# A change to a kernel

A Trainium2 kernel in Tile. Each change is traced through the code before it is run; then its result is given, and at the end why.

## The inputs

From the reference program:

~~~python
D_MODEL = 1024
BATCH = 1
SEQ = 512
DEPTH = 1
DEC_BATCH = 1
DEC_SEQ = 256
PAST_LEN = 128
N_HEADS = 8
QK_NOPE = 64
QK_ROPE = 32
V_HEAD = 64
Q_LORA = 384
KV_LORA = 256
ATTN_WIDTH = N_HEADS * V_HEAD
ROPE_THETA = 10000.0
Q_BLOCK = 128
ATTN_SCALE = (QK_NOPE + QK_ROPE) ** -0.5
CONV_CH = D_MODEL - ATTN_WIDTH
CONV_K = 31
CONV_PAD = (CONV_K - 1) // 2
IN_WIDTH = Q_LORA + KV_LORA + QK_ROPE + 2 * CONV_CH
MIX_WIDTH = ATTN_WIDTH + CONV_CH
D_FF = -(-8 * D_MODEL // (3 * 256)) * 256
EPS = 1e-6
kernel_name = "hymba_mla_conformer_encoder"
_first_inputs = setup_inputs
_narrow_inputs = setup_inputs
~~~

The reference program's inputs, by name, type and shape:

~~~text
x_prompt: float32 [1, 512, 1024]
x_sample: float32 [1, 256, 1024]
norm1_g: float32 [1, 1024]
w_in: float32 [1, 1024, 1696]
q_norm_g: float32 [1, 384]
w_uq: float32 [1, 384, 768]
kv_norm_g: float32 [1, 256]
w_ukv: float32 [1, 256, 1024]
dw_w: float32 [1, 31, 512]
dw_b: float32 [1, 512]
conv_ln_g: float32 [1, 512]
conv_ln_b: float32 [1, 512]
attn_out_g: float32 [1, 512]
conv_out_g: float32 [1, 512]
w_out: float32 [1, 1024, 1024]
norm2_g: float32 [1, 1024]
w_gate: float32 [1, 1024, 2816]
w_up: float32 [1, 1024, 2816]
w_down: float32 [1, 2816, 1024]
final_g: float32 [1024]
~~~

## The kernel

This version passes the check below. Parts that the changes do not touch are left out, as marked.

~~~python
import math
from contextlib import ExitStack
import numpy as np
import concourse.bass as bass
import concourse.tile as tile
from concourse import mybir
from concourse.masks import make_identity
from concourse._compat import with_exitstack
F32 = mybir.dt.float32
F32R = mybir.dt.float32r
BF16 = mybir.dt.bfloat16
AF = mybir.ActivationFunctionType
ALU = mybir.AluOpType
AX = mybir.AxisListType
PSUM = bass.MemoryType.PSUM
D = 1024
S0, S1 = 512, 256
T = S0 + S1
NB = T // 128
H, DN, DR, DV = 8, 64, 32, 64
DQ = DN + DR
QL, KL = 384, 256
CC = 512
KW = 31
PAD = 15
FF = 2816
NF = FF // 128
EPS = 1e-6
SCALE = DQ ** -0.5
C_G1, C_QG, C_KG, C_DW, C_DB, C_LG, C_LB, C_OG, C_COS, C_SIN = 0, 8, 11, 13, 137, 141, 145, 149, 157, 253
C_N = 349
RATE = {"A": 0.6, "B": 1.4, "C": 0.5, "D": 1.0, "S": 1.0, "F": 1.2}
SAMPLE_RATE = 0.2
TAPW = 4
# ... lines 35 to 51 left out
):
    nc = tc.nc
    ACT, DVE, POOL, PE = nc.scalar, nc.vector, nc.gpsimd, nc.tensor
    def pool(name, bufs=1, side="left", space=None, reuse="pool"):
        if space is None:
            cm = tc.tile_pool(name=name, bufs=bufs, side=side, reuse_waits=reuse)
        else:
            cm = tc.tile_pool(name=name, bufs=bufs, space=space, side=side, reuse_waits=reuse)
        es = ExitStack()
        p = es.enter_context(cm)
        return p, es.close
    cpool = ctx.enter_context(tc.tile_pool(name="cpool", bufs=1))
    small = ctx.enter_context(tc.tile_pool(name="small", bufs=4))
    stg = ctx.enter_context(tc.tile_pool(name="stg", bufs=4))
    arena = ctx.enter_context(tc.tile_pool(name="arena", bufs=1))
    dram = ctx.enter_context(tc.tile_pool(name="dram", bufs=1, space=bass.MemoryType.DRAM))
    NSA = 4608
    uid = [0]
    def nm(s):
        uid[0] += 1
        return f"{s}_{uid[0]}"
    def region(tag, cols, dtype):
        return arena.tile([128, cols], dtype, tag=tag, name=nm(tag))
    ra_ = region("ra", 12288, F32R)
    sas = [region(f"sa{i}", NSA, F32R) for i in range(2)]
    def load(src, cols):
        t = stg.tile([128, 1024], F32, tag="st", name=nm("st"))
        nc.sync.dma_start(t[:, :cols], src)
        return t
    last_act = [None]
    def split(dst_hi, dst_lo, src, scale=None):
        if scale is None:
            last_act[0] = ACT.copy(dst_hi, src)
            DVE.tensor_sub(dst_lo, src, dst_hi.bitcast(F32))
        else:
            ACT.activation(dst_hi, src, AF.Copy, scale=scale)
            DVE.scalar_tensor_tensor(dst_lo, src, scale, dst_hi.bitcast(F32), ALU.mult, ALU.subtract)
    def wsplit(wp, src, cols, scales=None):
        t = load(src, cols)
        hi, lo = wp(cols), wp(cols)
        if scales is None:
            split(hi, lo, t[:, :cols])
        else:
            n = cols // len(scales)
            for i, sc in enumerate(scales):
                sl = slice(i * n, (i + 1) * n)
                split(hi[:, sl], lo[:, sl], t[:, sl], sc)
        return hi, lo
    ident = cpool.tile([128, 128], F32, name="ident")
    make_identity(nc, ident)
    ones = cpool.tile([128, 128], F32, name="ones")
    DVE.memset(ones, 1.0)
    mhalf = cpool.tile([128, 8], F32, name="mhalf")
    DVE.memset(mhalf, -0.5)
    g1 = cpool.tile([128, 8], F32, name="g1")
    nc.scalar.dma_start(g1, cst[:, C_G1 : C_G1 + 8])
    c = cpool.tile([128, C_N], F32, name="c")
    r1 = cpool.tile([128, NB], F32, name="r1")
    r1sq = cpool.tile([128, NB], F32, name="r1sq")
    rsum = cpool.tile([128, NB, H], F32, name="rsum")
    asum = cpool.tile([128, NB, H], F32, name="asum")
    ngmx = cpool.tile([128, NB, H], F32, name="ngmx")
    fq = cpool.tile([128, NB], F32, name="fq")
    fms = cpool.tile([128, 2 * NB], F32, name="fms")
    def rpow(ms, scale, n, tag):
        v = small.tile([128, n], F32, tag=tag + "v", name=nm("v"))
        POOL.tensor_scalar(v, ms, scale, EPS, ALU.mult, ALU.add)
        r = small.tile([128, n], F32, tag=tag + "r", name=nm("r"))
        POOL.tensor_tensor(r, v, mhalf[:, :n], op=ALU.pow)
        return r
    SEQ = ((0, S0), (S0, S1))
    SB = ((0, 4), (4, 2))
    def rtiles(parts=128):
        at = {(0, 0): 0, (0, 1): 4096, (1, 0): 8192, (1, 1): 10240}
        return [
            [
                ra_[:parts, at[s, w] : at[s, w] + 8 * SEQ[s][1]].rearrange("p (k n) -> p k n", k=8)
                for w in range(2)
            ]
            for s in range(2)
        ]
    def sa(off, cols):
        i = off // NSA
        return sas[i][:, off - i * NSA : off - i * NSA + cols]
# ... lines 136 to 140 left out
    def wab(cols=1024):
        i = wturn[0] % 12
        wturn[0] += 1
        if i < 8:
            return sa(i // 4 * NSA + i % 4 * 1024, cols)
        return wab2.tile([128, cols], F32R, tag="w", name=nm("w"))
# ... lines 147 to 149 left out
    acc = [[accp.tile([128, n], F32, tag=f"acc{s}{i}", name=f"acc{s}{i}") for i in range(4)] for s, (_, n) in enumerate(SEQ)]
    u = [
        [up.tile([128, n + 2 * PAD], F32, tag=f"u{s}", name=f"u{s}{i}", bufs=4) for i in range(4)]
# ... lines 153 to 159 left out
    def conv_chunk(i, j):
        return wsplit(wab, wconv[i, j], 1024)
    ss = small.tile([128, NB], F32, tag="ss", name="ss")
    xr = [xrp.tile([128, D], F32, tag="xr", name=nm("xr"), bufs=2) for _ in range(NB)]
# ... lines 164 to 170 left out
    t0 = stg.tile([128, 1024], F32, tag="st", name=nm("st"))
# ... lines 172 to 191 left out
    rb = ta.tile([128, T], F32, name="rb")
    def build_rb():
        v1 = small.tile([128, NB], F32, tag="v1", name="v1")
        DVE.tensor_scalar(v1, ss, 1.0, EPS, ALU.mult, ALU.add)
        POOL.tensor_tensor(r1, v1, mhalf[:, :NB], op=ALU.pow)
        DVE.tensor_mul(r1sq, r1, r1)
        pr = [psA.tile([128, 512], F32, tag="p", name=nm("prb")) for _ in range(2)]
        for b in range(NB):
            dg = ta.tile([128, 128], F32, tag="dg", name=nm("dg"), bufs=3)
            DVE.tensor_scalar_mul(dg, ident, r1[:, b : b + 1])
            PE.matmul(pr[b // 4][:, (b % 4) * 128 : (b % 4 + 1) * 128], ones, dg, start=True, stop=True)
        for s, (o, n) in enumerate(SEQ):
            ACT.activation(rb[:, o : o + n], pr[s][:, :n], AF.Copy, scale=0.5)
    def conv_taps(i, s):
        w = lambda j: c[:, C_DW + i * KW + j : C_DW + i * KW + j + 1]
        n = SEQ[s][1]
        a, us = acc[s][i], u[s][i]
        ACT.activation(a, us[:, :n], AF.Identity, bias=c[:, C_DB + i : C_DB + i + 1], scale=w(0))
        for j in range(1, KW):
            yield n / 512, lambda j=j: DVE.scalar_tensor_tensor(a, us[:, j : j + n], w(j), a, ALU.mult, ALU.add)
    taps = [[], []]
    def next_tap(s):
        while taps[s]:
            g = taps[s].pop(0)
            nxt = next(g, None)
            if nxt is not None:
                taps[s].insert(min(TAPW - 1, len(taps[s])), g)
                return nxt
        return None
    pace = {"rate": 0.0, "due": 0.0, "s": SAMPLE_RATE}
    def tap_some(t):
        pace["due"] += t * (pace["rate"] if taps[0] else pace["rate"] * pace["s"])
        while pace["due"] > 0:
            nxt = next_tap(0) or next_tap(1)
            if nxt is None:
                pace["due"] = 0.0
                return
            cost, issue = nxt
            pace["due"] -= cost
            issue()
    def tap_all(s):
        while True:
            nxt = next_tap(s)
            if nxt is None:
                return
            nxt[1]()
    def pinned(ins):
        if pin[0]:
            tc.keep_in_program_order(ins)
    pin = [False]
    def mm(out, lhsT, rhs, start, stop):
        pinned(PE.matmul(out, lhsT, rhs, start=start, stop=stop))
        n = rhs.shape[-1]
        tap_some(n / 2400 * (4 if rhs.dtype == F32 else 1))
    pcs = {}
    pace["rate"] = RATE["A"]
    def glu(i):
        for s, (o, n) in enumerate(SEQ):
            t1 = ta.tile([128, 512], F32, tag="t1", name=nm("t1"), bufs=2)
            t2 = ta.tile([128, 512], F32, tag="t2", name=nm("t2"), bufs=2)
            DVE.tensor_mul(t1[:, :n], pcs[i][1][s], rb[:, o : o + n])
            ACT.activation(t1[:, :n], t1[:, :n], AF.Tanh)
            DVE.tensor_mul(t2[:, :n], pcs[i][0][s], rb[:, o : o + n])
            DVE.scalar_tensor_tensor(
                u[s][i][:, PAD : PAD + n], t1[:, :n], 1.0, t2[:, :n], ALU.add, ALU.mult
            )
            taps[s].append(conv_taps(i, s))
    WTN = [960] * 4 + [768] * 2
    wt_ch = []
    def wt_load():
        j = len(wt_ch)
        wt_ch.append(wsplit(wab, wtm[:, j * 960 : j * 960 + WTN[j]], WTN[j]))
    for i in range(4):
        pp = [psA.tile([128, 512], F32, tag="p", name=nm("pc")) for _ in range(3)]
# ... lines 266 to 291 left out
    def ring(p):
        return lambda cols: p.tile([128, cols], F32R, tag="w", name=nm("w"))
# ... lines 294 to 296 left out
    def wkv_load():
        kk = len(wkv)
        wkv.append(wsplit(ring(wkvp), wukv[:, kk, :], 1024, [c[:, C_KG + kk : C_KG + kk + 1]]))
    cq = [[cTp.tile([128, 3, n], F32R, name=f"cq{s}{w}") for w in range(2)] for s, (_, n) in enumerate(SEQ)]
    ck = [[cTp.tile([128, 2, n], F32R, name=f"ck{s}{w}") for w in range(2)] for s, (_, n) in enumerate(SEQ)]
    krope = cTp.tile([128, NB, DQ], F32, name="krope")
    POOL.memset(krope[:, :, :DN], 0.0)
    def rope(dst, src, b, n, tp):
        cs = c[:, None, C_COS + b * 16 : C_COS + (b + 1) * 16].to_broadcast([128, 2 * n, 16])
        sn = c[:, None, C_SIN + b * 16 : C_SIN + (b + 1) * 16].to_broadcast([128, 2 * n, 16])
        if tp is None:
            t_ = stg.tile([128, 1024], F32, tag="st", name=nm("st"))
# ... lines 309 to 312 left out
        else:
            tcs = tp.tile([128, n, 2, 16], F32, tag=f"rc{n}", name=nm("rc"), bufs=2)
            tsn = tp.tile([128, n, 2, 16], F32, tag=f"rs{n}", name=nm("rs"), bufs=2)
# ... lines 316 to 324 left out
    def loc(b):
        s = b // 4
        return s, slice((b % 4) * 128, (b % 4 + 1) * 128)
    def tm_mm(b, hook=None):
        pq = psA.tile([128, 512], F32, tag="p", name=nm("pq"))
        pt = psA.tile([128, 512], F32, tag="p", name=nm("pt"))
# ... lines 331 to 341 left out
        ms = small.tile([128, 2], F32, tag="ms", name=nm("ms"))
        scr = tb_.tile([128, QL], BF16, tag="scr", name=nm("scr"), bufs=1)
        zq = tb_.tile([128, QL], F32, tag="zq", name=nm("zq"), bufs=2)
        zk = tb_.tile([128, KL], F32, tag="zk", name=nm("zk"), bufs=2)
        kr = tb_.tile([128, DR], F32, tag="kr", name=nm("kr"), bufs=2)
# ... lines 347 to 351 left out
        fk = small.tile([128, 1], F32, tag="fk", name=nm("fk"))
# ... lines 353 to 357 left out
    def tm_tr(b):
        zq, zk = zs.pop(b)
        s, bs = loc(b)
        p1 = psA.tile([128, 512], F32, tag="p", name=nm("ptq"))
        p2 = psA.tile([128, 512], F32, tag="p", name=nm("ptk"))
        for k in range(2):
            PE.transpose(p2[:, k * 128 : (k + 1) * 128], zk[:, k * 128 : (k + 1) * 128], ident)
        for k in range(3):
            PE.transpose(p1[:, k * 128 : (k + 1) * 128], zq[:, k * 128 : (k + 1) * 128], ident)
        split(ck[s][0][:, :, bs], ck[s][1][:, :, bs], p2[:, :256].rearrange("p (k n) -> p k n", k=2))
        split(cq[s][0][:, :, bs], cq[s][1][:, :, bs], p1[:, :384].rearrange("p (k n) -> p k n", k=3))
    for b in range(NB):
        tm_mm(b, (lambda: glu(3)) if b == 0 else None)
        if b == 0:
            ta_close()
# ... lines 373 to 379 left out
    def kr_up(s):
        b0, nb = SB[s]
        n = SEQ[s][1]
        pk = psA.tile([128, 512], F32, tag="p", name=nm("pkr"))
        for b in range(nb):
            PE.transpose(pk[:DQ, b * 128 : (b + 1) * 128], krope[:, b0 + b, :], ident)
        kh, kl = kT[s][0][DN:DQ], kT[s][1][DN:DQ]
        ACT.copy(kh[:, 0, :], pk[DN:DQ, :n])
        DVE.tensor_sub(kl[:, 0, :], pk[DN:DQ, :n], kh[:, 0, :].bitcast(F32))
    def kr_copy(s, h):
        if h < H:
            for t in kT[s]:
                ACT.copy(t[DN:DQ, h, :], t[DN:DQ, 0, :].bitcast(F32))
    def q_up(b):
        s, bs = loc(b)
        pp = [psA.tile([128, 512], F32, tag="p", name=nm("pqu")) for _ in range(2)]
# ... lines 396 to 406 left out
    def q_rope(b):
        qr = qt[b].rearrange("p (h d) -> p h d", h=H)[:, :, DN:]
        rope(qr, qr, b, H, None)
    def v_up(b):
        s, bs = loc(b)
        pv = psA.tile([128, 512], F32, tag="p", name=nm("pv"))
        for kk in range(2):
            for x, w in ((0, 0), (0, 1), (1, 0)):
                mm(
                    pv, ck[s][x][:, kk, bs], wkv[kk][w][:, 512:1024],
                    start=(kk == 0 and x == 0 and w == 0), stop=(kk == 1 and x == 1),
                )
        ACT.copy(vt[b], pv)
    def k_up(p, s):
        n = SEQ[s][1]
        pp = psA.tile([128, 512], F32, tag="p", name=nm("pku"))
# ... lines 423 to 438 left out
    def wqt(cols):
        qturn[0] += 1
        return sa(4608 + (qturn[0] - 1) * 768, cols)
    vt = [vp.tile([128, H * DV], F32, tag=f"v{b}", name=f"vt{b}") for b in range(NB)]
# ... lines 443 to 471 left out
    TAGS = {
# ... lines 473 to 478 left out
    def pst(kind, name):
        ch = TAGS[kind]
        p, tag, bufs = ch[turn[kind] % len(ch)]
        turn[kind] += 1
        return p.tile([128, 512], F32, tag=tag, name=nm(name), bufs=bufs)
    attnT = [atp.tile([128, 4, n], F32, name=f"attnT{s}") for s, (_, n) in enumerate(SEQ)]
    rc = cpool.tile([128, NB], F32, name="rc")
    ra = cpool.tile([128, NB], F32, name="ra")
    def acc_cols(s, i, b=None):
        return acc[s][i] if b is None else acc[s][i][:, b * 128 : (b + 1) * 128]
    cz = {}
    def conv_ln(b):
        s = b // 4
        pt = pst("l", "pcl")
        for i in range(4):
            pinned(PE.transpose(pt[:, i * 128 : (i + 1) * 128], acc_cols(s, i, b % 4), ident))
        bst = small.tile([128, 6], F32, tag="bst", name=nm("bst"))
        mv = small.tile([128, 2], F32, tag="mv", name=nm("mv"))
        DVE.bn_stats(bst, pt)
        DVE.bn_aggr(mv, bst)
        rs = rpow(mv[:, 1:2], 1.0, 1, "ln")
        nmr = small.tile([128, 1], F32, tag="nmr", name=nm("nmr"))
        POOL.tensor_scalar(nmr, mv[:, 0:1], rs, -1.0, ALU.mult, ALU.mult)
        z = up.tile([128, CC], F32, tag="u0", name=nm("z"), bufs=4)
        ACT.activation(z, pt, AF.Identity, bias=nmr, scale=rs)
        cz[b] = z
    prcs = {}
    def conv_act1(s, i):
        b0, nb = SB[s]
        n = SEQ[s][1]
        pt = pst("l", "pca")
        for b in range(nb):
            pinned(PE.transpose(pt[:, b * 128 : (b + 1) * 128], cz[b0 + b][:, i * 128 : (i + 1) * 128], ident))
        if s == 0:
            yt = tmp.tile([128, 512], F32, tag="th", name=nm("yt"), bufs=3)
            th = tmp.tile([128, 512], F32, tag="th", name=nm("th"), bufs=3)
        else:
            h = slice(i % 2 * 256, i % 2 * 256 + 256)
            if i == 0:
                prcs["y"] = tmp.tile([128, 512], F32, tag="th", name=nm("yt"), bufs=3)
            if i % 2 == 0:
                prcs["h"] = tmp.tile([128, 512], F32, tag="th", name=nm("th"), bufs=3)
            yt, th = prcs["y"][:, h], prcs["h"][:, h]
        g, bb = c[:, C_LG + i : C_LG + i + 1], c[:, C_LB + i : C_LB + i + 1]
        ACT.activation(yt[:, :n], pt[:, :n], AF.Identity, bias=bb, scale=g)
        ACT.activation(th[:, :n], yt[:, :n], AF.Tanh, scale=0.5)
        d = acc_cols(s, i)
        DVE.scalar_tensor_tensor(d, th[:, :n], 1.0, yt[:, :n], ALU.add, ALU.mult)
        ACT.activation(th[:, :n], d, AF.Square, scale=0.5 * CC ** -0.5)
        prcs[s, i] = th
    def conv_act2(s, i):
        b0, nb = SB[s]
        if i == 0:
            prcs[s] = pst("o", "prc")
        pr, th = prcs[s], prcs.pop((s, i))
        for b in range(nb):
            mm(
                pr[:, 2 * b : 2 * b + 2], th[:, b * 128 : (b + 1) * 128], ones[:, :2],
                start=(i == 0 and b == 0), stop=(i == 3 and b == nb - 1),
            )
        if i < 3:
            return
        v = small.tile([128, 4], F32, tag="rcv", name=nm("rcv"))
        DVE.tensor_scalar(
            v[:, :nb], pr[:, : 2 * nb].rearrange("p (b two) -> p b two", two=2)[:, :, 0],
            1.0, EPS, ALU.mult, ALU.add,
        )
        bs = slice(b0, b0 + nb)
        POOL.tensor_tensor(rc[:, bs], v[:, :nb], mhalf[:, :nb], op=ALU.pow)
        POOL.tensor_scalar(rc[:, bs], rc[:, bs], 0.5, None, ALU.mult)
    zat = {}
    def attn_norm(b):
        attn_norm1(b)
        attn_norm2(b)
    def attn_norm1(b):
        s, bs = loc(b)
        pt = pst("l", "pan")
        for i in range(4):
            pinned(PE.transpose(pt[:, i * 128 : (i + 1) * 128], attnT[s][:, i, bs], ident))
        zat[b] = z = up.tile([128, CC], F32, tag="u0", name=nm("z"), bufs=4)
        DVE.tensor_mul(
            z.rearrange("p (h d) -> p h d", h=H),
            pt.rearrange("p (h d) -> p h d", h=H),
            rsum[:, b, :].unsqueeze(2).to_broadcast([128, H, DV]),
        )
    def attn_norm2(b):
        s, bs = loc(b)
        z = zat.pop(b)
        p2 = pst("l", "pcb")
        for i in range(4):
            pinned(PE.transpose(p2[:, i * 128 : (i + 1) * 128], z[:, i * 128 : (i + 1) * 128], ident))
        split(mT[s][0][:, :4, bs], mT[s][1][:, :4, bs], p2.rearrange("p (k n) -> p k n", k=4))
        ms = small.tile([128, 1], F32, tag="cms", name=nm("cms"))
        th = tmp.tile([128, CC], F32, tag="th", name=nm("th"), bufs=3)
        ACT.activation(th, z, AF.Square, scale=CC ** -0.5, accum_out=ms)
        v = small.tile([128, 1], F32, tag="crv", name=nm("v"))
        POOL.tensor_scalar(v, ms, 1.0, EPS, ALU.mult, ALU.add)
        POOL.tensor_tensor(ra[:, b : b + 1], v, mhalf[:, :1], op=ALU.pow)
    sas[1] = region("sa1", NSA, F32)
    PT_ = [sa(NSA + i * 512, 512) for i in (8,)]
    PT_ += [dp.tile([128, 512], F32, tag=f"PT{i}", name=f"PT{i}") for i in range(7)]
    ptile = [0]
    def pt_tile():
        ptile[0] += 1
        return PT_[(ptile[0] - 1) % 8]
    units = [(1, (2 * p, 2 * p + 1)) for p in range(H // 2)] + [(0, (h,)) for h in range(H)]
    qTs, Ps, PTs = {}, {}, {}
    pturn = [0]
    def st_q(un):
        s, hs = units[un]
        b0, nb = SB[s]
        pt = pst("t", "ptq")
        for j, h in enumerate(hs):
            for b in range(nb):
                o = (j * nb + b) * 128
                PE.transpose(pt[:DQ, o : o + 128], qt[b0 + b][:, h * DQ : (h + 1) * DQ], ident)
        qh = dp.tile([DQ, 512], F32R, tag="qh", name=nm("qh"), bufs=2)
        ql = dp.tile([DQ, 512], F32R, tag="ql", name=nm("ql"), bufs=2)
        split(qh, ql, pt[:DQ, :])
        qTs[un] = qh, ql
    def st_s(un):
        s, hs = units[un]
        b0, nb = SB[s]
        n = SEQ[s][1]
        m = len(hs)
        qh, ql = qTs.pop(un)
        Ps[un] = []
        for b in range(nb):
            ps = pst("s", "pss")
            P = sa(NSA + (pturn[0] % 8) * 512, 512)
            pturn[0] += 1
            for j, h in enumerate(hs):
                q_ = slice((j * nb + b) * 128, (j * nb + b + 1) * 128)
                js = slice(j * n, (j + 1) * n)
                kh, kl = kT[s][0][:, h, :], kT[s][1][:, h, :]
                mm(ps[:, js], qh[:, q_], kh, start=True, stop=False)
                mm(ps[:, js], qh[:, q_], kl, start=False, stop=False)
                mm(ps[:, js], ql[:, q_], kh, start=False, stop=True)
            mx = ngmx[:, b0 + b, hs[0] : hs[0] + m]
            DVE.tensor_reduce(mx, ps.rearrange("p (j n) -> p j n", j=m), AX.X, ALU.max, negate=True)
            for j, h in enumerate(hs):
                js = slice(j * n, (j + 1) * n)
                ACT.activation(
                    P[:, js], ps[:, js], AF.Exp,
                    bias=ngmx[:, b0 + b, h : h + 1], accum_out=asum[:, b0 + b, h : h + 1],
                )
            Ps[un].append(P)
    def st_t(un):
        s, hs = units[un]
        nb = SB[s][1]
        n = SEQ[s][1]
        P = Ps.pop(un)
        PTs[un] = []
        for kt in range(nb):
            pt = pst("t", "ptp")
            for j in range(len(hs)):
                for b in range(nb):
                    o = (j * nb + b) * 128
                    PE.transpose(pt[:, o : o + 128], P[b][:, j * n + kt * 128 : j * n + (kt + 1) * 128], ident)
            PT = pt_tile()
            ACT.copy(PT, pt)
            PTs[un].append(PT)
    def st_v(un):
        s, hs = units[un]
        b0, nb = SB[s]
        n = SEQ[s][1]
        p = hs[-1] // 2
        po = pst("o", "po")
        for kt in range(nb):
            for j in range(2):
                h = 2 * p + j
                PT = PTs[un - 1 + j][kt] if s == 0 else PTs[un][kt][:, j * n : (j + 1) * n]
                mm(
                    po[j * DV : (j + 1) * DV, :n], vt[b0 + kt][:, h * DV : (h + 1) * DV], PT,
                    start=(kt == 0), stop=(kt == nb - 1),
                )
        ACT.copy(attnT[s][:, p, :], po[:, :n])
    def unit_step(i):
        if i < 4:
            kr_copy(0, 2 * i + 1)
            kr_copy(0, 2 * i + 2)
        if i + 1 < len(units):
            st_q(i + 1)
        if i < len(units):
            st_s(i)
        if i >= 1:
            st_t(i - 1)
            s, hs = units[i - 1]
            if hs[-1] % 2 == 1:
                st_v(i - 1)
            if hs[-1] == H - 1:
                bs = slice(SB[s][0], SB[s][0] + SB[s][1])
                DVE.reciprocal(rsum[:, bs, :], asum[:, bs, :])
    x1 = {}
    xall = xp.tile([128, NB * D], F32, name="xall")
    def load_x(b):
        x1[b] = xall[:, b * D : (b + 1) * D]
        nc.sync.dma_start(x1[b], xtok[b * 128 : (b + 1) * 128, :])
    def mtiles(off):
        return [
            [
                ra_[:, off[s] + w * 4 * n : off[s] + (w + 1) * 4 * n].rearrange("p (k n) -> p k n", k=4)
                for w in range(2)
            ]
            for s, (_, n) in enumerate(SEQ)
        ]
    mT = mtiles((0, 4096))
    cvT = mtiles((8192, 6144))
    def conv_split(s):
        for k in range(4):
            split(cvT[s][0][:, k, :], cvT[s][1][:, k, :], acc[s][k])
    def og(k):
        return c[:, C_OG + k : C_OG + k + 1]
    def conv_w(o):
        sas[o] = region(f"sa{o}", NSA, F32R)
        at = iter([o * 4608 + i * 1024 for i in range(4)])
        return [wsplit(lambda cols: sa(next(at), cols), wout[o, kp], 1024, [og(2 * kp), og(2 * kp + 1)]) for kp in (2, 3)]
    def out_mm(p, b, t, w):
        s, bs = loc(b)
        for k in range(4):
            wk = w(k)
            for x, y_ in ((0, 0), (0, 1), (1, 0)):
                mm(p, t[s][x][:, k, bs], wk[y_], start=(k == 0 and x == 0 and y_ == 0), stop=(k == 3 and x == 1))
    def out_add(p, b, o, f):
        xs = x1[b][:, o * 512 : (o + 1) * 512]
        DVE.scalar_tensor_tensor(xs, p, f[:, b : b + 1], xs, ALU.mult, ALU.add)
    def out_conv(b, o, wc_, p):
        def w(k):
            return [t[:, (k % 2) * 512 : (k % 2 + 1) * 512] for t in wc_[k // 2]]
        out_mm(p, b, cvT, w)
        out_add(p, b, o, rc)
    def oc(b, o):
        out_conv(b, o, wc1 if o else wc0, pst("s", "pe"))
    st_q(0)
    for i in range(len(units) + 1):
        unit_step(i)
        if i < 3:
            pin[0] = True
            for b in (2 * i, 2 * i + 1) if i < 2 else ():
                q_rope(b)
            pin[0] = False
        if i == LN0:
            tap_all(0)
            pace["s"] = 1.0
            pin[0] = True
            conv_ln(0)
            conv_ln(1)
            pin[0] = False
        elif i == LN0 + 1:
            conv_ln(2)
            conv_ln(3)
        elif i == LN0 + 2:
            for k in range(4):
                conv_act1(0, k)
                conv_act2(0, k)
            for b in range(NB):
                load_x(b)
        elif i == LN0 + 4:
            attn_norm(4)
            attn_norm(5)
            conv_split(0)
        elif i == LN0 + 7:
            wc0 = conv_w(0)
    oc(0, 0)
    oc(1, 0)
    wc1 = conv_w(1)
    pin[0] = True
    TAGS["l"] += TAGS["t"]
    TAGS["s"].append(TAGS["o"][0])
    attn_norm1(0)
    attn_norm1(1)
    oc(2, 0)
    attn_norm2(0)
    attn_norm2(1)
    attn_norm1(2)
    attn_norm1(3)
    oc(3, 0)
    attn_norm2(2)
    attn_norm2(3)
    TAGS["s"].pop()
    oc(0, 1)
    tap_all(1)
    oc(1, 1)
    conv_ln(4)
    conv_ln(5)
    oc(2, 1)
    for k in range(4):
        conv_act1(1, k)
    oc(3, 1)
    for k in range(4):
        conv_act2(1, k)
    conv_split(1)
    psX_close()
    psD_close()
    ps8, ps8_close = pool("ps8", space=PSUM, reuse="tile")
    def in_turn(tiles):
        at = [0]
        def take(*_):
            at[0] += 1
            return tiles[(at[0] - 1) % len(tiles)]
        return take
    bank = in_turn([ps8.tile([128, 512], F32, tag=f"g{i}", name=f"bank{i}") for i in range(8)])
    for b in (4, 5):
        out_conv(b, 0, wc0, bank("pe"))
        out_conv(b, 1, wc1, bank("pe"))
    dp_close()
    tmp_close()
    at_close()
    u_close()
    acc_close()
    rawp, raw_close = pool("rawp", reuse="tile")
    wp2, wp2_close = pool("wp2", side="right", reuse="tile")
    et, et_close = pool("et", side="right", reuse="tile")
    g2 = et.tile([128, D], F32, tag="g2", name="g2")
    nc.sync.dma_start(g2, rows[0:1, :].to_broadcast([128, D]))
    HT = 384
    def blk(t, i):
        return t[:, i * 1536 : (i + 1) * 1536].rearrange("p (k n) -> p k n", k=4)
    wxp, wx_close = pool("wxp", reuse="tile")
    wring = in_turn([wp2.tile([128, 512], F32R, tag=f"w{i}", name=f"wr{i}") for i in range(16)])
    vring = in_turn(vt)
    sring = in_turn([stg.tile([128, 1024], F32, tag="st", name=f"sr{i}") for i in range(4)])
    def w2(cols=512):
        return wring()[:, :cols]
    def v_tile(cols=512):
        return vring()[:, :cols]
    def load_t(src, cols):
        t = sring()
        nc.sync.dma_start(t[:, :cols], src)
        return t
    raw = [[rawp.tile([128, 4, HT], F32, tag=f"b{i}{j}", name=f"b{i}{j}") for j in range(2)] for i in range(2)]
    B11, B21, B22 = [[blk(sas[(2 * i + w) // 3], (2 * i + w) % 3) for w in range(2)] for i in range(3)]
    T2, T4, T3, T1 = [[blk(ra_, 2 * i + w) for w in range(2)] for i in range(4)]
    parts = {(0, 0): B11, (1, 0): B21, (1, 1): B22}
    x1d = [dram.tile([128, D], F32, name=f"x1d{b}") for b in range(NB)]
    def attn_w(o):
        ws = []
        for kp in range(2):
            t = load_t(wout[o, kp], 1024)
            for i in range(2):
                hi, lo = w2(), w2()
                split(hi, lo, t[:, i * 512 : (i + 1) * 512], og(2 * kp + i))
                ws.append((hi, lo))
        return ws
    def out_attn(b, o, w):
        p = bank("pa")
        out_mm(p, b, mT, lambda k: w[k])
        out_add(p, b, o, ra)
    sqs = {}
    def x1_norm(b):
        ms = small.tile([128, 2], F32, tag="nms", name=nm("nms"))
        halves = [slice(q * 512, (q + 1) * 512) for q in range(2)]
        sqs[b] = sq = [v_tile() for q in range(2)]
        for q in range(2):
            junk = et.tile([128, 512], BF16, tag="jk", name=nm("jk"))
            ACT.activation(junk, x1[b][:, halves[q]], AF.Square, scale=1.0 / 32.0, accum_out=ms[:, q : q + 1])
            DVE.tensor_mul(sq[q], x1[b][:, halves[q]], g2[:, halves[q]])
        nc.sync.dma_start(x1d[b], x1[b])
        v = small.tile([128, 1], F32, tag="nmv", name=nm("nmv"))
        POOL.tensor_scalar(v, ms[:, 0:1], ms[:, 1:2], EPS, ALU.add, ALU.add)
        r = small.tile([128, 1], F32, tag="nmr2", name=nm("nmr2"))
        POOL.tensor_tensor(r, v, mhalf[:, :1], op=ALU.pow)
        DVE.tensor_scalar_mul(sq[1], sq[1], r)
        ACT.activation(sq[0], sq[0], AF.Copy, scale=r)
    def x1_turn(b):
        th, bs = b // 3, slice((b % 3) * 128, (b % 3 + 1) * 128)
        sq = sqs.pop(b)
        for q in range(2):
            pt = bank("pft")
            for k in range(4):
                pinned(PE.transpose(pt[:, k * 128 : (k + 1) * 128], sq[q][:, k * 128 : (k + 1) * 128], ident))
            src = pt.rearrange("p (k n) -> p k n", k=4)
            ACT.copy(raw[q][th][:, :, bs], src)
            if (q, th) in parts:
                h, l = parts[q, th]
                split(h[:, :, bs], l[:, :, bs], src)
    def t_blocks(i):
        bs = slice(i * 128, (i + 1) * 128)
        return bs, [raw[q][h][:, :, bs] for q, h in ((0, 0), (0, 1), (1, 0), (1, 1))]
    def t_sums(i):
        bs, (b11, b12, b21, b22) = t_blocks(i)
        t = v_tile().rearrange("p (k n) -> p k n", k=4)
        DVE.tensor_sub(t, b22, b12)
        split(T3[0][:, :, bs], T3[1][:, :, bs], t)
        DVE.tensor_sub(b12, b11, b12)
        split(T1[0][:, :, bs], T1[1][:, :, bs], b12)
        DVE.scalar_tensor_tensor(b22, b12, -1.0, b22, ALU.mult, ALU.subtract)
        DVE.tensor_add(b21, b22, b21)
    def t_split2(i):
        bs, (b11, b12, b21, b22) = t_blocks(i)
        split(T2[0][:, :, bs], T2[1][:, :, bs], b22)
        split(T4[0][:, :, bs], T4[1][:, :, bs], b21)
    x_pair = in_turn([xall[:, i * 768 : (i + 1) * 768].rearrange("p (t n) -> p t n", t=2) for i in range(8)])
    def wpair(src):
        hi, lo = w2(), w2()
        split(hi, lo, src)
        return hi, lo
    def prod(w, t, name):
        p = bank(name)[:, :HT]
        for k in range(4):
            ks = slice(k * 128, (k + 1) * 128)
            for i, j in ((0, 0), (0, 1), (1, 0)):
                mm(
                    p, w[i][:, ks], t[j][:, k, :],
                    start=(k == 0 and i == 0 and j == 0), stop=(k == 3 and i == 1),
                )
        return p
    KA, KB = slice(0, 512), slice(512, 1024)
    units_g = {}
    def g_m1(f, g, w=None):
        units_g[f] = A = x_pair()
        ACT.copy(A[:, 0, :], prod(w or wpair(g[:, KA]), B11, "m1"))
    def g_m2(f, g, w=None):
        m1, c11 = units_g[f][:, 0, :], units_g[f][:, 1, :]
        DVE.tensor_add(c11, prod(w or wpair(g[:, KB]), B21, "m2"), m1)
        ACT.activation(c11, c11, AF.Silu)
        if f < NFILL:
            nc.sync.dma_start(filld[f], units_g[f])
    def g_rest(f, g, u, m2):
        A = units_g[f]
        if f < NFILL:
            A = x_pair()
            nc.sync.dma_start(A, filld[f])
        m1, sg = A[:, 0, :], A[:, 1, :]
        Bt, Ct = x_pair(), x_pair()
        if f >= NP:
            At = x_pair()
            nc.sync.dma_start(At, actd[f - NP])
        v3, c22, v2, c12 = Bt[:, 0, :], Bt[:, 1, :], Ct[:, 0, :], Ct[:, 1, :]
        s1, s2, s3, s4 = [v_tile() for _ in range(4)]
        DVE.tensor_add(s1, u[:, KA], u[:, KB])
        DVE.tensor_add(s2, g[:, KA], s1)
        DVE.tensor_add(s3, g[:, KA], u[:, KA])
        DVE.tensor_add(s4, g[:, KB], s2)
        if f == 0:
            p5 = prod(wpair(s1), T1, "p5")
            p7 = prod(wpair(s3), T3, "p7")
            DVE.tensor_add(v2, prod(wpair(s2), T2, "p6"), m1)
        else:
            DVE.tensor_add(v2, prod(wpair(s2), T2, "p6"), m1)
            p5 = prod(wpair(s1), T1, "p5")
            p7 = prod(wpair(s3), T3, "p7")
        DVE.tensor_add(c12, p5, v2)
        DVE.tensor_add(v3, p7, v2)
        DVE.tensor_add(c22, p5, v3)
        p4 = prod(wpair(u[:, KB]), T4, "p4")
        if m2:
            g_m2(f, g)
        DVE.tensor_sub(m1, p4, v3)
        DVE.tensor_add(c12, prod(wpair(s4), B22, "p3"), c12)
        ACT.activation(c12, c12, AF.Silu)
        if f < NP:
            DVE.tensor_mul(v3, sg, m1)
            DVE.tensor_mul(c22, c12, c22)
            nc.sync.dma_start(actd[f], Bt)
            DVE.tensor_add(v2, v3, c22)
            nc.sync.dma_start(sumd[2][f], v2)
        else:
            i = f - NP
            a12, a22 = act1[:, i, 0, :], act1[:, i, 1, :]
            a11, a21 = At[:, 0, :], At[:, 1, :]
            DVE.tensor_mul(a12, sg, m1)
            DVE.tensor_mul(a22, c12, c22)
            DVE.tensor_add(a21, a21, a22)
            nc.sync.dma_start(sumd[0][i], a21)
            DVE.tensor_add(a11, a11, a21)
            nc.sync.dma_start(sumd[1][i], a11)
            DVE.tensor_add(v2, a12, a11)
            nc.sync.dma_start(sumd[3][i], v2)
    NP = NF // 2
    NFILL = 8
    filld = [dram.tile([128, 2, HT], F32, name=f"filld{f}") for f in range(NFILL)]
    sumd = [[dram.tile([128, HT], F32, name=f"sumd{i}_{f}") for f in range(NP)] for i in range(4)]
    actd = [dram.tile([128, 2, HT], F32, name=f"actd{f}") for f in range(NP)]
    wa = [attn_w(o) for o in range(2)]
    wx = [wxp.tile([128, 512], F32R, name=f"wx{i}") for i in range(2)]
    def both(b):
        for o in range(2):
            out_attn(b, o, wa[o])
        x1_norm(b)
    both(4)
    both(0)
    x1_turn(4)
    both(1)
    x1_turn(0)
    both(2)
    x1_turn(1)
    gs = {}
    gw = {}
    def gs_load(f):
        if f < NFILL:
            gs[f] = load_t(wgu[f, 0], 1024)
    def prep(f):
        if f < NFILL:
            gw[f] = [wpair(gs[f][:, ks]) for ks in (KA, KB)]
    for f in range(3):
        gs_load(f)
    both(5)
    split(wx[0], wx[1], gs[0][:, KA])
    t_sums(1)
    x1_turn(2)
    out_attn(3, 0, wa[0])
    gw[0] = wx, wpair(gs[0][:, KB])
    out_attn(3, 1, wa[1])
    x1_turn(5)
    x1_norm(3)
    prep(1)
    behind = {0: lambda: t_sums(2), 1: lambda: t_sums(0), 2: lambda: t_split2(1), 3: lambda: t_split2(2), 4: lambda: t_split2(0)}
    for f in range(NFILL):
        gs_load(f + 3)
# ... lines 989 to 1000 left out
    act1 = kp_.tile([128, NP, 2, HT], F32, name="act1")
# ... lines 1002 to 1011 left out
    NQ = (NP + 1) // 2
    ADD, SUB = ALU.add, ALU.subtract
    def w_load(i, j, q):
        n = min(2, NP - 2 * q)
        t = sring().rearrange("p (f c) -> p f c", f=2)
        src = wdn[i * NP + 2 * q : i * NP + 2 * q + n, :, j * 512 : (j + 1) * 512]
        nc.sync.dma_start(t[:, :n, :], src.rearrange("f p c -> p f c"))
        return t
    def a_load(q, srcs, a=None):
        if a is None:
            a = aring()
        for f, i in pairs(q):
            nc.sync.dma_start(a[:, i, :], srcs[f])
        return a
    def pairs(q):
        return [(f, f - 2 * q) for f in range(2 * q, min(2 * q + 2, NP))]
    def h_mm(p, f, b, al, wl):
        for x, y_ in ((0, 0), (0, 1), (1, 0)):
            mm(
                p, al[x][:, b * 128 : (b + 1) * 128], wl[y_],
                start=(f == 0 and x == 0 and y_ == 0), stop=(f == NP - 1 and x == 1),
            )
    def h_one(ps, f, a, w):
        al = [w2(HT) for _ in range(2)]
        split(al[0], al[1], a)
        wl = wpair(w)
        for b in range(3):
            h_mm(ps[b], f, b, al, wl)
    def x_half(b, o):
        return x1[b][:, o * 512 : (o + 1) * 512]
    def h_add1(p, b, o, op=ADD):
        xs = x_half(b, o)
        DVE.tensor_tensor(xs, xs, p, op=op)
    def h_adds(ps, th, o, op=ADD):
        return [lambda b=b: h_add1(ps[b], 3 * th + b, o, op) for b in range(3)]
    def m_adds(ps):
        return [lambda b=b: DVE.tensor_add(ms_[b], ps[b], ms_[b]) for b in range(3)]
    def fins(th, o):
        return [lambda b=b: fin_half(b, o) for b in range(3 * th, 3 * th + 3)]
    def banks(name):
        return [bank(name) for _ in range(3)]
    def fin_half(b, o):
        xs = x_half(b, o)
        ACT.activation(junk_, xs, AF.Square, scale=1.0 / 32.0, accum_out=fms[:, 2 * b + o : 2 * b + o + 1])
        DVE.tensor_mul(xs, xs, fg[o])
        if o:
            fin_eps(b)
    fme = {}
    def fin_eps(b):
        fme[b] = small.tile([128, 1], F32, tag="fme", name=nm("fme"), bufs=NB)
        POOL.tensor_scalar(fme[b], fms[:, 2 * b + 1 : 2 * b + 2], 1.0, EPS, ALU.mult, ALU.add)
    def finish(b, last=None):
        r = small.tile([128, 1], F32, tag="fmr", name=nm("fmr"))
        v = small.tile([128, 1], F32, tag="fmv", name=nm("fmv"))
# ... lines 1066 to 1084 left out
    NS = 2
# ... lines 1086 to 1104 left out
    def m1_copy(ps):
        for b in range(3):
            ACT.copy(ms_[b], ps[b])
    m1_out = [lambda ps=ps: m1_copy(ps)] + h_adds(ms_, 0, 0)
    def product(name, row, sums, combine, out):
        ps = banks(name)
        for q in range(NQ):
            w = w_load(*row, q)
            a = a_load(q, sums) if sums else None
            for f, i in pairs(q):
                h_one(ps, f, a[:, i, :] if sums else act1[:, f, 1, :], combine(q, f, i, w[:, i, :]))
                if f >= 3:
                    for step in out[2 * f - 6 : 2 * f - 4]:
                        step()
        return ps
    def t1(q, f, i, w):
        if q < NS:
            if i == 0:
                first[q] = w_load(0, 0, q)
            DVE.tensor_sub(tw[f], first[q][:, i, :], w)
        else:
            DVE.tensor_sub(tw[f], tw[f], w)
        return tw[f]
    def t2(q, f, i, w):
        DVE.scalar_tensor_tensor(tw[f], tw[f], -1.0, w, ALU.mult, SUB)
        return tw[f]
    def t3(q, f, i, w):
        DVE.scalar_tensor_tensor(w, tw[f], -1.0, w, ALU.mult, SUB)
        return w
    def t4(q, f, i, w):
        DVE.tensor_add(w, tw[f], w)
        return w
    ps = product("p5", (0, 1), sumd[0], t1, m1_out)
    ps = product("p6", (1, 1), sumd[1], t2, h_adds(ps, 0, 1) + h_adds(ps, 1, 1))
    ps = product("p3", (1, 1), sumd[3], lambda q, f, i, w: w, m_adds(ps) + h_adds(ms_, 0, 1))
    ps = product("p7", (0, 0), sumd[2], t3, h_adds(ps, 0, 1) + fins(0, 1))
    ps = product("p4", (1, 0), None, t4, m_adds(ps) + h_adds(ms_, 1, 1) + fins(1, 1) + h_adds(ms_, 1, 0))
# ... lines 1142 to 1146 left out
    for q in range(NQ):
        w = w_load(1, 0, q)
        for f, i in pairs(q):
# ... lines 1150 to 1152 left out
            with tc.issue_after(behind_p4):
                split(wl[f][0], wl[f][1], w[:, i, :])
    pm = [bank("hd") for _ in range(4)]
    for f in range(NP):
        for b in range(2):
# ... lines 1158 to 1162 left out
    lms = small.tile([128, 1], F32, tag="lms", name="lms")
# ... lines 1164 to 1186 left out
def _layout(v):
# ... lines 1188 to 1219 left out
    ang = pos[:, None] * inv[None, :]
    tb = lambda m: m.astype(f).reshape(NB, 128, 16).transpose(1, 0, 2).reshape(128, NB * 16)
    col = lambda g, n: g.reshape(n, 128).T
    dw = v["dw_w"][0].reshape(KW, 4, 128).transpose(2, 1, 0).reshape(128, 4 * KW)
    a["cst"] = np.concatenate(
# ... lines 1225 to 1241 left out
_NAMES = ["xT", "xtok", "wconv", "wtm", "wuq", "wukv", "wout", "wgu", "wdn", "cst", "rows"]
def kernel(**inputs):
# ... lines 1244 to 1247 left out
    args = [
        nc.dram_tensor(n, arrays[n].shape, mybir.dt.from_np(arrays[n].dtype), kind="ExternalInput").ap()
        for n in _NAMES
    ]
    out = nc.dram_tensor("y", (T, D), F32, kind="ExternalOutput").ap()
# ... lines 1253 to 1258 left out
~~~

## The check

Each version is built for the chip and then run in the instruction-level simulator with its race detector on. The run must end, and the outputs must be finite and agree with the reference within bounds. A version can fail by a data race, a semaphore race, a deadlock, NaN or inf, wrong values, a read of memory that it has not written, or a refusal by the build. The simulator fills memory that was never written with NaN and refuses most reads of bytes that still belong to an earlier tile. Tile gives a tile its slot at its first write; tiles of one tag take their slots in the order in which the code first writes them, while other ready work may be reordered; a deadlock over slots is found when the kernel is built.

## Change 1, to the kernel above

~~~diff
--- before.py
+++ after.py
@@ -702,10 +702,10 @@
     def out_add(p, b, o, f):
         xs = x1[b][:, o * 512 : (o + 1) * 512]
         DVE.scalar_tensor_tensor(xs, p, f[:, b : b + 1], xs, ALU.mult, ALU.add)
+    def conv_k(wc_):
+        return lambda k: [t[:, (k % 2) * 512 : (k % 2 + 1) * 512] for t in wc_[k // 2]]
     def out_conv(b, o, wc_, p):
-        def w(k):
-            return [t[:, (k % 2) * 512 : (k % 2 + 1) * 512] for t in wc_[k // 2]]
-        out_mm(p, b, cvT, w)
+        out_mm(p, b, cvT, conv_k(wc_))
         out_add(p, b, o, rc)
     def oc(b, o):
         out_conv(b, o, wc1 if o else wc0, pst("s", "pe"))
@@ -741,33 +741,37 @@
             wc0 = conv_w(0)
     oc(0, 0)
     oc(1, 0)
-    wc1 = conv_w(1)
     pin[0] = True
     TAGS["l"] += TAGS["t"]
     TAGS["s"].append(TAGS["o"][0])
     attn_norm1(0)
     attn_norm1(1)
+    wc1 = conv_w(1)
     oc(2, 0)
     attn_norm2(0)
     attn_norm2(1)
+    oc(3, 0)
+    tap_all(1)
+    TAGS["s"].pop()
+    oc(0, 1)
+    conv_ln(4)
+    conv_ln(5)
+    oc(1, 1)
     attn_norm1(2)
     attn_norm1(3)
-    oc(3, 0)
+    for k in range(4):
+        conv_act1(1, k)
+    oc(2, 1)
     attn_norm2(2)
     attn_norm2(3)
-    TAGS["s"].pop()
-    oc(0, 1)
-    tap_all(1)
-    oc(1, 1)
-    conv_ln(4)
-    conv_ln(5)
-    oc(2, 1)
-    for k in range(4):
-        conv_act1(1, k)
     oc(3, 1)
+    conv_split(1)
+    p40 = pst("s", "pe")
+    out_mm(p40, 4, cvT, conv_k(wc0))
     for k in range(4):
         conv_act2(1, k)
-    conv_split(1)
+    out_add(p40, 4, 0, rc)
+    oc(4, 1)
     psX_close()
     psD_close()
     ps8, ps8_close = pool("ps8", space=PSUM, reuse="tile")
@@ -778,9 +782,8 @@
             return tiles[(at[0] - 1) % len(tiles)]
         return take
     bank = in_turn([ps8.tile([128, 512], F32, tag=f"g{i}", name=f"bank{i}") for i in range(8)])
-    for b in (4, 5):
-        out_conv(b, 0, wc0, bank("pe"))
-        out_conv(b, 1, wc1, bank("pe"))
+    out_conv(5, 0, wc0, bank("pe"))
+    out_conv(5, 1, wc1, bank("pe"))
     dp_close()
     tmp_close()
     at_close()
~~~

### Trace

1. The diff, hunk by hunk.
- `conv_k(wc_)` takes over the slicing closure of `out_conv`, with the same index expression.
- `wc1 = conv_w(1)` moves behind `attn_norm1(0)` and `attn_norm1(1)`. It touches tag `sa1`, the `st` staging tiles, ACT and DVE.
- `tap_all(1)`, `conv_ln(4)`, `conv_ln(5)` and `TAGS["s"].pop()` move up. `attn_norm1(2/3)`, `conv_act1(1,k)` and `attn_norm2(2/3)` interleave with `oc(...)`. Tags touched: `u0` (4 slots), `th` (3 slots), and PSUM kinds `l`, `s`, `o`.
- `conv_split(1)` moves ahead of `conv_act2(1,k)`. Block 4, half 0 becomes `p40`, with matmuls before and `out_add` after `conv_act2`; `oc(4, 1)` follows.
- The bank loop keeps only block 5.

2. Closure and names. `conv_k(wc0)(k)` gives `t[:, (k%2)*512 : ...]` of `wc0[k//2]`: k=0 columns 0–511 of pair 0, k=3 columns 512–1023 of pair 1, as before. `oc` reads `wc1` when called. Its first call with o=1 is `oc(0, 1)`, after the moved assignment. `oc(2, 0)` and `oc(3, 0)` take `wc0`. Every name exists before use.

3. Can the moved `conv_w(1)` overwrite live bytes? `sas[1] = region("sa1", NSA, F32R)` makes a new tile of a one-slot tag. The old `sa1` tile held P (`sa(NSA + (pturn[0] % 8) * 512, 512)`) and one PT tile. Their last readers are `st_t` and `st_v`, inside the unit loop, which ends before `oc(0, 0)`. `attn_norm1` reads `attnT` and `rsum` and writes a `u0` tile, never `sa1`. The new tile's first write waits for accessors that are all earlier in the code. Offsets are 4608 + 0, 1024, 2048, 3072 for hi/lo of two pairs; the last ends at 4096 of 4608 columns.

4. Tag `u0`, four slots. In the new order the z tiles are: attention 4, 5; attention 0, 1; `cz[4]`, `cz[5]`; attention 2, 3. `attn_norm2(0)` and `attn_norm2(1)` read z0 and z1 before `conv_ln(4)`. When z2 and z3 are written, cz4 and cz5 are still live for `conv_act1(1, k)`. That makes four live tiles in four slots. Even in strict rotation cz4 takes the slot of attention 4, long read, and z2 takes that of z0, whose last readers (the transposes and the Square in `attn_norm2(0)`) stand earlier. No held tile is needed by a successor.

5. Convolution data. `tap_all(1)` issues every remaining sequence-1 tap before `conv_ln(4)` transposes `acc[1]`. `conv_ln(4)` and `(5)` both fill `cz` before `conv_act1(1, 0)`, which overwrites `acc[1][0]` through `d = acc_cols(s, i)`. All eight transposes of the normalisation precede that write in the code, and tracked dependencies order it. Complete.

6. Tag `th`, three slots: the tightest place. `conv_act1(1, 0)` makes y and h0, and `conv_act1(1, 2)` makes h1. h0 is read by `conv_act2(1, 0)` and `(1, 1)`, h1 by `(1, 2)` and `(1, 3)`, now after `attn_norm2(2)` and `attn_norm2(3)`, each of which writes its own `th` tile. Do five tiles fit? y is last read by the `scalar_tensor_tensor` of `conv_act1(1, 3)`, before `attn_norm2(2)`, so its slot frees. The Square of `attn_norm2(2)` takes that slot. That tile has no reader: `accum_out=ms` carries the result, so it is released when the Square completes. `attn_norm2(3)` then finds that slot free, while h0 and h1 stay held.

7. The same place under strict rotation instead of a free pool. The fifth tile would then wait for h0, held until `conv_act2(1, 1)`. The matmuls of `p40` come before that on PE, pinned by `pin[0] = True`, and need the `ACT.copy` calls of `conv_split(1)`. If those stood behind the waiting Square, a cycle would result. Tile, however, allocates slots from a pool of free ones, with a release per tile depending on its accessors, so the slot freed in step 6 serves. A rotating allocator could turn this into a deadlock only if those copies also stood behind the waiting Square, and no printed line imposes rotation.

8. PSUM kinds. `TAGS["s"].append(TAGS["o"][0])` still covers just `oc(2, 0)` and `oc(3, 0)`, as both versions make those two `s` calls between append and pop. The next `s` tile, for `oc(0, 1)`, therefore gets the same turn and list length as before. The list itself is in lines left out. `p40` is held across `conv_act2`, whose `pr` comes from `pst("o", "prc")`. Two live tiles never share a bank, so the start flag of `pr` cannot clear bits of `p40`; the Trainium skill's PSUM page states that clearing covers the bank and written quadrants, and here the banks differ. `p40` has also finished its group before `pr` starts.

9. Could `p40` hang? Its matmuls need `cvT[1]`, written by `conv_split(1)` from `acc[1]`, whose last writes are in `conv_act1(1, 3)`. Then `pr` needs `th` tiles already squared. `out_add(p40, 4, 0, rc)` needs `rc[:, 4]`, written by `conv_act2(1, 3)` through POOL after a DVE read of `pr`. None of these needs `p40` released. `oc(4, 1)` asks for its `s` tile after the DVE add that releases `p40`, so even a single slot would suffice. The chain is forward only.

10. `cvT[1]` bytes. `mtiles((8192, 6144))` places it at columns 6144–8191 of `ra_`: hi 6144–7167, lo 7168–8191. `mT[0]` ends at 4096, `mT[1]` at 6144, and `cvT[0]` starts at 8192. `attn_norm2(2)` and `(3)` write `mT[0]` only. For b=4, `loc` gives s=1 and columns 0–127. Disjoint.

11. Coverage of sums and pool closing. Convolution adds occur for blocks 0–3 in both halves, block 4 through `p40` and `oc(4, 1)`, and block 5 through the two banks: twelve, as before. `rc` for blocks 4 and 5 is written before each of their adds. `psX_close()` and `psD_close()` follow the last use of `p40` and `pr`. `mT[0]` is complete before `both(0)`. The `l` tiles are each consumed by one ACT or DVE stage right after their transposes.

12. Small tags `bst`, `mv`, `lnv`, `lnr`, `nmr`, `cms` and `crv` have four slots and short lives; `conv_ln` only runs in pairs. Operand engines and shapes are those already used: ACT and DVE read PSUM, POOL reads SBUF.

13. Weighing. No access loses its producer, and no cycle follows from the printed lines. The riskiest new access is the `th` write in `attn_norm2(3)` while h0 and h1 are held; it is closed by y's last read in `conv_act1(1, 3)` and the unread tile of `attn_norm2(2)`. The residual risk is a slot deadlock. The forecast is a pass.

Verdict before the run: it passes the check (chance of passing: 80 in 100).

### Result

The version passed the check. It also gave the right result on a Trainium2 chip.

## Why change 1 passed

A near version read memory that it had not written, or went out of bounds:

~~~text
RuntimeError: Attempt to read data for sbuf tensor rc_1739 (id: 179) accessed memory that's uninitialized
~~~

From that version to this one:

~~~diff
--- before.py
+++ after.py
@@ -703,8 +703,8 @@
         xs = x1[b][:, o * 512 : (o + 1) * 512]
         DVE.scalar_tensor_tensor(xs, p, f[:, b : b + 1], xs, ALU.mult, ALU.add)
+    def conv_k(wc_):
+        return lambda k: [t[:, (k % 2) * 512 : (k % 2 + 1) * 512] for t in wc_[k // 2]]
     def out_conv(b, o, wc_, p):
-        def w(k):
-            return [t[:, (k % 2) * 512 : (k % 2 + 1) * 512] for t in wc_[k // 2]]
-        out_mm(p, b, cvT, w)
+        out_mm(p, b, cvT, conv_k(wc_))
         out_add(p, b, o, rc)
     def oc(b, o):
@@ -767,7 +767,9 @@
     oc(3, 1)
     conv_split(1)
-    oc(4, 0)
+    p40 = pst("s", "pe")
+    out_mm(p40, 4, cvT, conv_k(wc0))
     for k in range(4):
         conv_act2(1, k)
+    out_add(p40, 4, 0, rc)
     oc(4, 1)
     psX_close()
~~~

The easiest place to break is block 4, half 0. `out_add` multiplies by `f[:, b : b + 1]`, which is `rc[:, 4:5]` for `out_add(p40, 4, 0, rc)`. Those columns have one writer: `conv_act2(1, 3)`, where `bs = slice(b0, b0 + nb)` is columns 4 and 5 and POOL writes `rc[:, bs]` twice. The earlier `conv_act2(0, 3)` fills only columns 0 to 3.

The passing version splits the call. `out_mm(p40, 4, cvT, conv_k(wc0))` needs only `cvT[1]` and `wc0`, so it may precede the loop over `conv_act2(1, k)`. `out_add(p40, 4, 0, rc)` stands after that loop, and so does `oc(4, 1)`.

The near version called `oc(4, 0)` before the loop. Its `out_add` therefore read column 4 before any line had written it, and the message names `rc_1739` as uninitialized. Tile orders a read behind the writes that precede it in the code; a write traced later cannot supply it. The rule comes from the code order, Tile's dependency tracking and the message.

Holding `p40` across the loop is safe: `pr` is another live tile, so its start flag clears bits in another bank, as the PSUM page and Tile's bank rule give it.

The trace in hindsight. The forecast was right. Step 9 decided it: it requires `rc[:, 4]` from `conv_act2(1, 3)` before the add, exactly what the near version lacked. Step 13 instead ranked the `th` write in `attn_norm2(3)` as riskiest.

Step 11 is false: "The `l` tiles are each consumed by one ACT or DVE stage". In `conv_ln`, `pt` is read by `DVE.bn_stats` and later by `ACT.activation`; in `attn_norm2`, `p2` is read by both `ACT.copy` and `DVE.tensor_sub` through `split`. The outcome does not depend on it.

Step 7's doubt about rotation is settled as far as this build goes: no slot deadlock. Steps 8 and 9 rest partly on the unprinted `TAGS` entries; the pass shows no deadlock there.

To carry over. When a matmul group and its scaled add are moved ahead of a block that also computes the scale, check the columns of the scale that the add reads against the line that writes those columns, separately from the matmul's own inputs.
